# A change to a kernel

A Trainium2 kernel in raw Bass. Each change is traced through the code before it is run; then its result is given, and at the end why.

## The inputs

From the reference program:

~~~python
D_MODEL = 2048
BATCH = 1
SEQ = 256
DEPTH = 1
M_HEADS = 4
M_HEAD_DIM = 256
M_WIDTH = M_HEADS * M_HEAD_DIM
M_CHUNK = 64
M_CONV = 4
A_HEADS = 8
A_HEAD_DIM = 128
A_WIDTH = A_HEADS * A_HEAD_DIM
MOBA_BLOCK = 256
MOBA_TOPK = 3
Q_CHUNK = 16
REL_BUCKETS = 32
REL_MAX_DIST = 128
N_GROUPS = 4
EXP_PER_GROUP = 8
N_EXPERTS = N_GROUPS * EXP_PER_GROUP
TOP_K_IN_GROUP = 2
D_FF_EXPERT = 256
N_BRANCH = 2
RMS_EPS = 1e-6
LN_EPS = 1e-5
IN_COLS = 4 * M_WIDTH + 2 * M_HEADS + 3 * A_WIDTH + N_BRANCH * D_MODEL
kernel_name = 'hybrid_mlstm_moba_hmoe'
_drawn_inputs = setup_inputs
def setup_inputs(seed: int = 0) -> dict:
    key = jax.random.key(seed)
    ks = jax.random.split(key, 20)
    f32 = jnp.float32
    def nrm(k, shape, scale):
        return jax.random.normal(k, shape, f32) * scale
    i_bias = nrm(ks[4], (DEPTH, M_HEADS), 0.1)
    f_bias = jnp.linspace(3.0, 6.0, M_HEADS, dtype=f32)[None, :] + nrm(ks[5], (DEPTH, M_HEADS), 0.1)
    return {
        'x': nrm(ks[0], (BATCH, SEQ, D_MODEL), 1.0),
        'norm1_g': 1.0 + nrm(ks[1], (DEPTH, D_MODEL), 0.02),
        'w_in': nrm(ks[2], (DEPTH, D_MODEL, IN_COLS), D_MODEL ** -0.5),
        'conv_w': nrm(ks[3], (DEPTH, M_CONV, 2 * M_WIDTH), M_CONV ** -0.5),
        'if_bias': jnp.concatenate([i_bias, f_bias], axis=-1),
        'mnorm_g': 1.0 + nrm(ks[6], (DEPTH, M_WIDTH), 0.02),
        'w_branch_m': nrm(ks[7], (DEPTH, M_WIDTH, D_MODEL), M_WIDTH ** -0.5),
        'w_branch_a': nrm(ks[8], (DEPTH, A_WIDTH, D_MODEL), A_WIDTH ** -0.5),
        'w_out': nrm(ks[9], (DEPTH, D_MODEL, D_MODEL), D_MODEL ** -0.5),
        'rel_bias': nrm(ks[10], (REL_BUCKETS, A_HEADS), 0.5),
        'norm2_g': 1.0 + nrm(ks[11], (DEPTH, D_MODEL), 0.02),
        'w_grp': nrm(ks[12], (DEPTH, D_MODEL, N_GROUPS), D_MODEL ** -0.5),
        'b_grp': nrm(ks[13], (DEPTH, N_GROUPS), 0.01),
        'w_exp': nrm(ks[14], (DEPTH, D_MODEL, N_EXPERTS), D_MODEL ** -0.5),
        'b_exp': nrm(ks[15], (DEPTH, N_EXPERTS), 0.01),
        'w1': nrm(ks[16], (DEPTH, N_EXPERTS, D_MODEL, D_FF_EXPERT), D_MODEL ** -0.5),
        'w3': nrm(ks[17], (DEPTH, N_EXPERTS, D_MODEL, D_FF_EXPERT), D_MODEL ** -0.5),
        'w2': nrm(ks[18], (DEPTH, N_EXPERTS, D_FF_EXPERT, D_MODEL), D_FF_EXPERT ** -0.5),
        'final_g': 1.0 + nrm(ks[19], (D_MODEL,), 0.02),
    }
def setup_inputs(seed=0):
    import zlib
    import numpy as np
    out = dict(_drawn_inputs(seed))
    spreads = {}
    factors = {'mnorm_g': 3.285, 'b_grp': 4.928, 'b_exp': 11.581, 'final_g': 8.509, 'norm2_g': 2.76}
    for name, (base, spread) in spreads.items():
        noise = np.random.default_rng([zlib.crc32(name.encode()), seed]).standard_normal(out[name].shape)
        drawn = base * np.exp(spread * noise) if base else spread * noise
        out[name] = __import__('jax').numpy.asarray(drawn.astype(out[name].dtype))
    for name, factor in factors.items():
        out[name] = (out[name] * factor).astype(out[name].dtype)
    return out
~~~

## The kernel

This version passes the check below. Parts that the changes do not touch are left out, as marked.

~~~python
from contextlib import ExitStack, contextmanager
import numpy as np
import concourse.bass as bass
from concourse import mybir
F32 = mybir.dt.float32
F32R = mybir.dt.float32r
I32 = mybir.dt.int32
ALU = mybir.AluOpType
ACT = mybir.ActivationFunctionType
AX = mybir.AxisListType
ds = bass.ds
P = 128
T = 256
TT = T // P
D = 2048
DC = D // P
# ... lines 17 to 22 left out
GROUPS, PER_GROUP = 4, 8
EXPERTS = GROUPS * PER_GROUP
FF = 256
FC = FF // P
# ... lines 27 to 32 left out
COL_GATES = COL_VA + A_WIDTH
UNIT = 256
HALF_K = DC // 2
RAW = 4
# ... lines 37 to 43 stand in the diff
UNITS_VO = 2 * M_WIDTH // UNIT
UNITS_VA = A_WIDTH // UNIT
UNITS_GATES = 2 * D // UNIT
UNITS_BRANCH = D // UNIT
# ... lines 48 to 56 left out
SLOTS = 64
PAIRS = 2 * T
CHUNKS = T // SLOTS
GROUPS_OUT = TT * D // 512
N_PAIRS = EXPERTS // 2
PARTS = 4
PART_K = DC // 2
REV = 384
G1_ROW, CONV_ROW, MN_ROW = 0, DC, DC + CONV * DC
G2_ROW = MN_ROW + M_WIDTH // P
PARAM_ROWS = G2_ROW + DC
# ... lines 68 to 78 left out
class Steps:
    def __init__(self, eng, sem):
        self.eng, self.sem, self.n, self.loops = eng, sem, 0, []
    def done(self, ins):
        ins.then_inc(self.sem, 1)
        self.n += 1
        value = self.n
        for i, per in self.loops:
            value = i * per + value
        self.eng.wait_ge(self.sem, value)
    @contextmanager
    def loop(self, start, end, per):
        entered = self.n
        with self.eng.Fori(start, end) as i:
# ... lines 93 to 97 left out
        self.n = entered + (end - start) * per
def layer(nc, x, norm1_g, w_in, conv_w, if_bias, mnorm_g, w_branch_m, w_branch_a, w_out, rel_bias,
          norm2_g, w_grp, b_grp, w_exp, b_exp, w1, w3, w2, final_g, onehot, out):
    ctx = ExitStack()
    with ctx:
        place = {"at": 2048, "end": 229 * 1000}
        def sb(name, shape, dt=F32, at=None):
            size = int(np.prod(shape[1:])) * 4
            where = place["at"] if at is None else at
            if at is None:
                place["at"] += (size + 31) // 32 * 32
            assert where + size <= place["end"], (name, where + size)
            return nc.alloc_sbuf_tensor_at(name, shape, dt, offset=where)
        def sem(name):
            return ctx.enter_context(nc.semaphore(name))
        KB = 1024
        AT_TOK = place["at"]
        AT_ACT = AT_TOK + 24 * KB
        AT_WRAW = AT_ACT + 32 * KB
        AT_WSPLIT = AT_WRAW + 32 * KB
        AT_GATES = AT_WSPLIT + 32 * KB
# ... lines 119 to 122 left out
        act_split = sb("act_split", [P, DC, 2, T], F32R, at=AT_ACT)
        wraw = sb("wraw", [P, RAW, HALF_K, UNIT], at=AT_WRAW)
        wsplit = sb("wsplit", [P, 2, HALF_K, 2, UNIT], F32R, at=AT_WSPLIT)
        gates = sb("gates", [P, 2 * DC, T], at=AT_GATES)
        xin = sb("xin", [P, TT, D], at=AT_GATES)
        qk = sb("qk", [P, 32, T], at=AT_QK)
        br_split = sb("br_split", [P, DC, 2, T], F32R, at=AT_QK)
        x2 = sb("x2", [P, TT, D], at=AT_TOK)
        xg = sb("xg", [P, DC, PAIRS + SLOTS], at=AT_TOK + 16 * KB)
        w13 = [sb("w13_a", [P, 2, DC, FF], at=AT_GATES), sb("w13_b", [P, 2, DC, FF], at=AT_WRAW)]
        AT_W2 = (place["end"] - 16 * KB) // 32 * 32
# ... lines 134 to 143 left out
        before = sb("before", [P, P])
# ... lines 145 to 197 left out
        brt = sb("brt", [P, GROUPS + EXPERTS])
        sq2 = sb("sq2", [P, TT, UNITS_OUT])
        lr = sb("lr", [P, TT, GROUPS + EXPERTS])
        iota_e = sb("iota_e", [P, EXPERTS])
        AT_HID = place["at"]
        place["at"] += 2 * KB
        iota_c = sb("iota_c", [P, CHUNKS, SLOTS])
        assert place["at"] - 3 * KB - 256 < AT_CONV, "what is written while w_out streams"
        rt = sb("rt", [P, 5, TT, EXPERTS])
        sc = sb("sc", [P, 12, TT])
        table = sb("table", [P, 2, EXPERTS])
        oh = sb("oh", [P, TT, 2, EXPERTS])
        mk = sb("mk", [P, TT, EXPERTS], F32R)
        wt = sb("wt", [P, TT, EXPERTS])
        rank = sb("rank", [P, TT, EXPERTS])
# ... lines 213 to 215 left out
        pos = sb("pos", [P, TT, EXPERTS])
        starts = sb("starts", [P, EXPERTS, CHUNKS])
        starts_i = sb("starts_i", [1, EXPERTS, CHUNKS], I32)
        most_i = sb("most_i", [1, 1], I32)
        AT_SEL = place["at"]
        sel = sb("sel", [P, TT, PAIRS], F32R)
        rms_diag = sb("rms_diag", [P, TT, P])
        assert place["at"] <= AT_W2
        xe = [sb("xe_a", [P, DC, SLOTS], at=AT_QK), sb("xe_b", [P, DC, SLOTS], at=AT_QK + 4 * KB)]
        xe_first = sb("xe_first", [P, DC, SLOTS], at=AT_TOK + 52 * KB)
# ... lines 226 to 240 left out
        ps = ctx.enter_context(nc.psum_tensor("ps", [P, 8, 512], F32))
        rev_dram = nc.dram_tensor("rev_dram", (A_HEADS, REV), F32, kind="Internal").ap()
        x_loaded = [sem("x_loaded_0"), sem("x_loaded_1")]
        par_loaded, late_loaded = sem("par_loaded"), sem("late_params_loaded")
        ident_ready, consts = sem("ident_ready"), sem("consts_ready")
        raw_loaded = [sem(f"raw_loaded{i}") for i in range(RAW)]
        rounded, split, used, acc_free = sem("rounded"), sem("split"), sem("used"), sem("acc_free")
        dve_s, pool_s = sem("dve_step"), sem("pool_step")
        squares, normed, turned, hi_ready, bank_free = (sem(n) for n in (
            "squares", "normed", "turned", "hi_ready", "bank_free"))
        param_turned, param_ready, wif_hi, wif_ready = (sem(n) for n in (
            "param_turned", "param_ready", "wif_hi", "wif_ready"))
        rev_summed, rev_ready, rev_stored, flip_loaded = (sem(n) for n in (
            "rev_summed", "rev_ready", "rev_stored", "bias_loaded"))
        conv_ready, conv_sig, first_tap, silu_done = (sem(n) for n in (
            "conv_ready", "conv_sigmoid", "first_tap", "silu_done"))
        if_products, if_copied, if_summed, absf_ready, expf_ready, onef_ready, lnf_ready, ls_ready, cum_summed, aa_ready = (
 sem(n) for n in ("if_products", "if_copied", "if_summed", "absf_ready", "expf_ready", "onef_ready", "lnf_ready",
                             "ls_ready", "cum_summed", "aa_ready"))
        aa_turned, aaT_ready, aa_spread, negM_ready, negM_turned, negMT_ready, mt_ready, expm_ready = (
            sem(n) for n in ("aa_turned", "aaT_ready", "aa_spread", "negM_ready", "negM_turned",
                             "negMT_ready", "mt_ready", "expm_ready"))
        o_ready, staged = sem("o_sigmoid_ready"), sem("staged")
        logits, scores, decay_arg, decay_exp = (sem(n) for n in (
            "logits_summed", "scores_summed", "decay_arg", "decay_exp"))
        negmax, prob_exp, prob_ready, scored_ready = (sem(n) for n in (
            "negmax_ready", "prob_exp", "prob_ready", "scored_ready"))
        prob_turned, num_summed, probT_ready, hm_ready, ha_summed, hm_turned, br_hi, br_lo = (
            sem(n) for n in ("prob_turned", "num_summed", "probT_ready", "hm_ready", "ha_summed",
                             "hm_turned", "branch_hi", "branch_lo"))
        root_go, root_done, gate_sig, y_sum, y_hi, y_ready = (sem(n) for n in (
            "root_go", "root_done", "gate_sigmoid", "y_sum", "y_hi", "y_ready"))
        x2_loaded, x2_ready, moe_par, iotas = (sem(n) for n in (
            "x2_loaded", "x2_ready", "expert_params_loaded", "iotas_ready"))
        squares2, x2_turned, x2T_ready, routed, wrt_ready = (sem(n) for n in (
            "squares2", "x2_turned", "x2T_ready", "router_summed", "router_weights_ready"))
        x2hi_ready, x2lo_ready = sem("x2hi_ready"), sem("x2lo_ready")
        lg_summed, lg_ready = sem("logits_by_expert_summed"), sem("logits_by_expert_copied")
        gexp_go, gexp_done, mk_ready, rank_summed, sel_ready, xg_summed, xg_act, xg_dve, tab_ready = (
            sem(n) for n in ("group_exp_go", "group_exp_done", "chosen_ready", "rank_summed",
                             "selection_ready", "gathered", "gathered_even", "gathered_odd",
                             "table_ready"))
        w13_loaded = [[sem(f"{w}_loaded_{h}") for h in ("first", "second")] for w in ("w1", "w3")]
        w2_loaded = [sem(f"w2_loaded{slot}") for slot in range(2)]
        w2_last = [sem(f"w2_last_piece{n}_loaded") for n in range(4)]
        xe_ready, h_parts, sg_ready, hid_ready, hid_turned, hidT_ready, y_summed, ys_ready = (
            sem(n) for n in ("xe_ready", "hidden_parts", "hidden_sigmoid", "hid_ready", "hid_turned",
                             "hidT_ready", "ye_summed", "ye_ready"))
        rms_diag_ready, rms_summed, rank_read, x2_whole, x2_final, sel_first, w3_last = (sem(n) for n in (
            "rms_diag_ready", "rms_row_summed", "ranks_and_rms_row_read", "x2_whole", "x2_final", "first_choice_marked",
# ... lines 291 to 296 stand in the diff
        out_right = [sem("out_right_0"), sem("out_right_1")]
        dve_x = sem("dve_expert_step")
        win_v = w_in.rearrange("(h k p) n -> p h k n", h=2, p=P)
        wout_v = w_out.rearrange("(h k p) n -> p h k n", h=2, p=P)
# ... lines 301 to 304 left out
        w1_v = w1.rearrange("e (p c) f -> p e c f", c=DC)
        w3_v = w3.rearrange("e (p c) f -> p e c f", c=DC)
# ... lines 307 to 310 left out
            return bank.rearrange("p (a n) -> p n a", a=2)
        tail_groups = [(0, 0), (1, 0), (0, 1), (1, 1), (0, 2), (1, 2), (0, 3), (1, 3)]
        tail_banks = (6, 7, 0, 1)
        LAST_COLUMNS = 5
# ... lines 315 to 321 stand in the diff
            with eng.If(most < SLOTS + 1):
                experts(1)
            with eng.Else():
                experts(CHUNKS)
            eng.end_ifs()
        @contextmanager
        def passes(eng, chunks, steps=None, per=0):
            if chunks == 1:
                yield 0
            elif steps is None:
                with eng.Fori(0, chunks) as c:
                    yield c
            else:
                with steps.loop(0, chunks, per) as c:
# ... lines 336 to 338 left out
        def _(sp):
            for t in range(TT):
                sp.dma_start(xin[:, t], x_v[:, t]).then_inc(x_loaded[t], 16)
            def load(slot, src, half):
                if half is not None:
                    sp.wait_ge(split, half + (1 - RAW))
                sp.dma_start(wraw[:, slot], src).then_inc(raw_loaded[slot], 16)
            def pair(col, half):
                for q in range(PAIR_HALVES):
                    load(q, win_v[:, q % 2, :, ds(col + (q // 2) * UNIT, UNIT)],
                         None if half is None else half + q)
            def pairs(start, units, col, unit):
                with sp.Fori(start, units // 2) as i:
                    pair(i * (2 * UNIT) + col, i * PAIR_HALVES + 2 * unit)
            pair(COL_QK, None)
            sp.dma_start(wif_raw[:], w_in[:, COL_IF:COL_QA].rearrange("(k p) n -> p k n", p=P)).then_inc(late_loaded, 16)
            sp.dma_start(ifb[:], if_bias.partition_broadcast(P)).then_inc(late_loaded, 16)
            sp.dma_start(relb[:], rel_bias).then_inc(late_loaded, 16)
            sp.dma_start(onehot_s[:], onehot).then_inc(late_loaded, 16)
            sp.dma_start(g2T[:], norm2_g.rearrange("(p c) -> p c", c=DC)).then_inc(late_loaded, 16)
            pairs(1, UNITS_QK, COL_QK, 0)
            sp.wait_ge(rev_ready, 1)
            sp.dma_start(rev_dram, rev[:]).then_inc(rev_stored, 16)
            sp.wait_ge(rev_stored, 16)
            for h in range(A_HEADS):
                sp.dma_start(bias_at[:, h], bass.AP(tensor=rev_dram.tensor, offset=h * REV + 1,
# ... lines 365 to 369 left out
            with sp.Fori(0, UNITS_BRANCH // 2) as i:
# ... lines 371 to 373 left out
            sp.wait_ge(br_lo, M_HEADS + 1)
            sp.dma_start(x2[:], x_v).then_inc(x2_loaded, 16)
            for q in range(PAIR_HALVES):
                load(q, wout_v[:, q // 2, :, (q % 2) * UNIT:(q % 2 + 1) * UNIT], 2 * UNIT_OUT + q)
            with sp.Fori(1, UNITS_OUT // 2) as i:
# ... lines 379 to 381 left out
            def load_part(b, e, part):
                w, h = divmod(part, 2)
                load_steps(b, e, w, h * PART_K, (h + 1) * PART_K, w13_loaded[w][h])
            def load_steps(b, e, w, first, end, loaded):
                sp.dma_start(w13[b][:, w, first:end], (w1_v, w3_v)[w][:, e, first:end]).then_inc(loaded, 16)
            def load_rows(slot, b, e):
                sp.dma_start(w2s[slot][b][:], w2_v[:, e]).then_inc(w2_loaded[slot], 16)
            sp.wait_ge(y_ready, UNITS_BRANCH + 1)
            for part in range(PARTS):
                load_part(0, 0, part)
            load_rows(0, 0, 0)
            for part in range(PARTS):
                sp.wait_ge(split, HALVES - 3 + part)
                load_part(1, 1, part)
            sp.wait_ge(used, HALVES - 1)
            load_rows(0, 1, 1)
            sp.wait_ge(used, HALVES)
            load_rows(1, 1, 3)
            sp.wait_ge(routed, 1)
            sp.wait_ge(x2lo_ready, UNITS_OUT)
            load_rows(1, 0, 2)
            def experts(chunks):
                def parts_done(i, part):
                    sp.wait_ge(h_parts, (i - 1) * (PARTS * chunks) + (PARTS * (chunks - 1) + part + 2))
                def next_hidden(i):
                    for w, w_v in enumerate((w1_v, w3_v)):
                        parts_done(i, 2 * w + 1)
                        for b in range(2):
                            sp.dma_start(w13[b][:, w], w_v[:, ds(i * 2 + b, 1)]).then_inc(w13_loaded[w][0], 16)
                def rows_free(i):
                    sp.wait_ge(y_summed, (i - 2) * (4 * chunks) + (4 * chunks + 1))
                def next_rows(i, slot):
# ... lines 414 to 423 stand in the diff
                    next_rows(i + 1, (i + 1) % 2)
                next_hidden(HALF_LEAD - 1)
                for i in range(HALF_LEAD, NO_LEAD):
                    rows_free(i)
# ... lines 428 to 430 left out
                with sp.Fori(NO_LEAD // 2, N_PAIRS // 2 - 1) as j:
# ... lines 432 to 434 left out
                for part in range(PARTS):
                    parts_done(LAST - 1, part)
                    for b in range(2):
                        load_part(b, 2 * (LAST - 1) + b, part)
                next_rows(LAST - 1, 0)
                for part in range(PARTS - 1):
                    parts_done(LAST, part)
                    for b in range(2):
                        load_part(b, 2 * LAST + b, part)
                parts_done(LAST, PARTS - 1)
                for first, loaded in ((DC // 2, w13_loaded[1][1]), (DC * 3 // 4, w3_last)):
                    for b in range(2):
                        load_steps(b, 2 * LAST + b, 1, first, first + DC // 4, loaded)
                rows_free(LAST)
                for n in range(4):
                    cols = slice(n * 512, (n + 1) * 512)
                    for b in range(2):
                        sp.dma_start(w2s[1][b][:, :, cols], w2_v[:, 2 * LAST + b, :, cols]).then_inc(w2_last[n], 16)
                load_final_g(chunks)
            def load_final_g(chunks):
                sp.wait_ge(xe_ready, EXPERTS * chunks)
                sp.dma_start(fin_g[:], final_g.partition_broadcast(P)).then_inc(fing_loaded, 16)
            by_most(sp, experts)
            quarter = D // 4
            for t, first, end, ready, count in ((1, 0, 1, out_left[1], 1), (1, 1, 2, out_left[1], 2), (0, 0, 2, out_left[0], 1),
                                                (1, 2, 4, out_right[1], 2), (0, 2, 4, out_right[0], 2)):
                cols = slice(first * quarter, end * quarter)
                sp.wait_ge(ready, count)
                sp.dma_start(out_v[:, t, cols], fin[:, t, cols]).then_inc(out_stored, 16)
            sp.wait_ge(out_stored, 16 * 5)
        @block.gpsimd
        def _(pool):
            steps = Steps(pool, pool_s)
            for primed in (silu_done, hm_turned, ha_summed, br_lo, y_sum, y_ready, x2_ready, h_parts,
# ... lines 469 to 507 left out
            pool.iota(iota_e[:], pattern=[[1, EXPERTS]], base=-SLOTS, channel_multiplier=0,
                      allow_small_or_imprecise_dtypes=True)
            pool.iota(iota_s[:], pattern=[[1, PAIRS]], base=0, channel_multiplier=0,
                      allow_small_or_imprecise_dtypes=True).then_inc(iotas, 1)
            root(22, TT, M_HEADS + 3)
# ... lines 513 to 518 stand in the diff
                cols = slice(n * 512, (n + 1) * 512)
                pool.tensor_tensor(x2g[:, t, cols], x2[:, t, cols], fin_g[:, cols], ALU.mult).then_inc(x2g_ready, 1)
            root(42, TT, M_HEADS + 4)
        @block.scalar
        def _(act):
# ... lines 524 to 531 left out
            def round_half(q, turn, half):
                act.wait_ge(raw_loaded[q % RAW], turn)
                if half is not None:
# ... lines 535 to 540 left out
            for g in range(DC // 2):
                if g % (DC // 4) == 0:
                    round_half(g // (DC // 4), 16, None)
# ... lines 544 to 638 left out
            act.dma_start(wrt[:, :, GROUPS:GROUPS + EXPERTS], w_exp.rearrange("(c p) n -> p c n", p=P)).then_inc(moe_par, 16)
# ... lines 640 to 644 left out
            def out_unit(i, u, end=False):
                n = i * 2 + u
                cols = ds(i * (2 * UNIT) + u * UNIT, UNIT)
                if not (end and u == 1):
# ... lines 649 to 651 left out
                if not end:
                    round_one(UNIT_OUT, 2 * u + 4, i)
                act.wait_ge(x2_ready, n + 2)
                if end and u == 1:
                    x2T_copy(u, n)
                act.activation(x2hi[:, :, cols], x2u[:, u], ACT.Copy).then_inc(x2hi_ready, 1)
                if end and u == 1:
# ... lines 659 to 669 left out
            out_unit(UNITS_OUT // 2 - 1, 0, end=True)
            out_unit(UNITS_OUT // 2 - 1, 1, end=True)
            act.wait_ge(gexp_go, 1)
            for t in range(TT):
                last = act.activation(rt[:, 4, t, 0:GROUPS], lr[:, t, 0:GROUPS], ACT.Exp, bias=sc[:, 1, t:t + 1],
                                      accum_out=sc[:, 2, t:t + 1])
            last.then_inc(gexp_done, 1)
            act.wait_ge(gexp_go, 2)
            act.activation(sc[:, 6], sc[:, 5], ACT.Exp).then_inc(gexp_done, 1)
            for c in range(0, DC, 2):
                act.wait_ge(xg_summed, c + 1)
                act.activation(xg[:, c, 0:PAIRS], ps[:, gather_bank(c)], ACT.Copy, scale=g2T[:, c:c + 1]).then_inc(xg_act, 1)
            def silu_and_turn(s):
                act.wait_ge(h_parts, s * PARTS + 3)
                act.wait_ge(slots_ready, s + 2)
                act.wait_ge(hid_ready, s + 1)
                act.activation(sg[:], ps[:, 0, 0:FF], ACT.Sigmoid, scale=slot_rms[:, 0:1]).then_inc(sg_ready, 1)
                act.wait_ge(hid_turned, s + 2)
                act.wait_ge(y_summed, s * 4 + 1)
# ... lines 689 to 700 stand in the diff
                        silu_and_turn(s)
                        ys_round(s, 0, 2)
                        ys_round(s, 2, 4)
                if chunks == 1:
# ... lines 705 to 712 left out
            def final_squares(groups):
                for g in groups:
                    t, n = tail_groups[g]
                    cols = slice(n * 512, (n + 1) * 512)
# ... lines 717 to 726 left out
            scaled(0, slice(0, D // 2)).then_inc(out_left[0], 1)
            scaled(0, slice(D // 2, D * 3 // 4)).then_inc(out_right[0], 1)
        @block.tensor
        def _(pe):
# ... lines 731 to 738 left out
            for g in range(DC // 2):
                if g == DC // 2 - 1:
# ... lines 741 to 747 left out
            def channel_half(banks, q, first, last_half, chunk_ready=None):
                w = wsplit[:, q % 2]
                for b in range(2):
                    for k in range(HALF_K):
# ... lines 752 to 754 left out
                        pe.matmul(banks[b], w[:, k, 0, b * P:(b + 1) * P], a, start=first and k == 0,
# ... lines 756 to 761 left out
            def token_half_in_place(banks, q, first, last_half):
                w = wsplit[:, q % 2]
                for t in range(TT):
                    for k in range(HALF_K):
                        a = act_of(q, k)
                        hi, lo = (a[:, part, t * P:(t + 1) * P] for part in range(2))
                        pe.matmul(banks[t][:, 0:UNIT], hi, w[:, k, 0], start=first and k == 0, stop=False)
# ... lines 769 to 772 left out
            def token_half(banks, q, first, last_half, rows_half=None):
                rows_half = q % 2 if rows_half is None else rows_half
                w = wsplit[:, q % 2]
                for t in range(TT):
                    for k in range(HALF_K):
                        a = act_of(rows_half, k)
                        pe.matmul(banks[t], a[:, 0, t * P:(t + 1) * P], w[:, k], start=first and k == 0,
# ... lines 780 to 783 left out
            def half(kind, q, half_no, unit_no, bank=0):
                pe.wait_ge(split, half_no + 1)
                if q % 2 == 0 and unit_no is not None:
# ... lines 787 to 885 left out
            def branch_pair(i):
                for q in range(PAIR_HALVES):
# ... lines 888 to 891 left out
                    for b in range(2):
                        bank = ps[:, 4 * (1 - q // 2) + 2 * (q % 2) + b]
                        for k in range(HALF_K):
                            a = br_split[:, (q % 2) * HALF_K + k]
                            hi, lo = (w[:, k, part, b * P:(b + 1) * P] for part in range(2))
# ... lines 897 to 906 left out
            n_r = GROUPS + EXPERTS
# ... lines 908 to 921 left out
            def out_pair(i, end=False):
                for u in range(2):
                    kind = token_half_in_place if end and u == 1 else token_half
# ... lines 925 to 941 left out
            out_pair(UNITS_OUT // 2 - 1, end=True)
# ... lines 943 to 952 left out
            pe.matmul(ps[:, 1, 0:EXPERTS], before_r[:], mk[:, 0], start=True, stop=True)
            pe.matmul(ps[:, 1, EXPERTS:2 * EXPERTS], ones_r[:], mk[:, 0], start=True, stop=False)
            pe.matmul(ps[:, 1, EXPERTS:2 * EXPERTS], before_r[:], mk[:, 1], start=False, stop=True)
            for t in range(TT):
                last = pe.matmul(ps[:, 1, 2 * EXPERTS:3 * EXPERTS], ones_r[:], mk[:, t], start=t == 0, stop=t == TT - 1)
# ... lines 958 to 966 left out
            parts = [part[:].rearrange("p t (q c) -> p t c q", c=DC) for part in (x2hi, x2lo)]
            def gather(c, t):
                for k, part in enumerate(parts):
                    last = pe.matmul(ps[:, gather_bank(c)], part[:, t, c], sel[:, t], start=t == 0 and k == 0,
                                     stop=t == TT - 1 and k == 1)
                if t == TT - 1:
# ... lines 973 to 986 stand in the diff
                pe.wait_ge(hidT_ready, s + 1)
                for t in range(TT):
# ... lines 989 to 1004 stand in the diff
                        if isinstance(i, int) and i == LAST and w == 1 and k == DC * 3 // 4:
                            pe.wait_ge(w3_last, 32)
                        for b in range(2):
                            last = pe.matmul(ps[b * SLOTS:(b + 1) * SLOTS, 2 * w, 0:FF], operands[b][:, k], w13[b][:, w, k],
                                             start=k == 0, stop=k == DC - 1)
                    last.then_inc(h_parts, 1)
                    if part == 0:
# ... lines 1012 to 1017 stand in the diff
                pe.wait_ge(slots_ready, s + 2)
                for f in range(FC):
                    last = pe.transpose(ps[:, 1, f * P:(f + 1) * P], hid[:, f * P:(f + 1) * P], ident[:])
                last.then_inc(hid_turned, 1)
            def rows(load_no, s, slot, ns=range(4)):
                pe.wait_ge(hidT_ready, s + 2)
                pe.wait_ge(ys_ready, s * 2 + 1)
                if load_no is not None:
                    pe.wait_ge(w2_loaded[slot], load_no * 32 + 32)
                for n in ns:
                    if load_no is None:
                        pe.wait_ge(w2_last[n], 32)
                    for f in range(FC):
                        for b in range(2):
                            last = pe.matmul(ps[b * SLOTS:(b + 1) * SLOTS, 2 + n],
                                             hidT[:, f, b * SLOTS:(b + 1) * SLOTS],
# ... lines 1034 to 1041 left out
            def scatter(s, half, groups):
                for g in groups:
                    if g % 4 == 0:
                        pe.wait_ge(ys_ready, s * 2 + (g // 4 + 2))
# ... lines 1046 to 1051 stand in the diff
                            s = i * chunks + c
                            hidden(i, s, xe)
# ... lines 1054 to 1060 stand in the diff
                    pair_in_chunks(LAST - 2, N_PAIRS // 2 - 2, 1)
# ... lines 1062 to 1070 stand in the diff
                    turn(i)
                    scatter(i - 1, half, (6, 7))
                with pe.Fori(0, N_PAIRS // 2 - 2) as j:
                    hidden_and_scatter(j * 2 + 1, 0)
# ... lines 1075 to 1099 left out
        def _(dve):
# ... lines 1101 to 1137 left out
            for c in range(DC):
# ... lines 1139 to 1148 left out
            def conv_pair(i, steps):
                for u in range(2):
# ... lines 1151 to 1162 left out
                    for j in range(1, CONV):
                        for b in range(2):
                            tap = params[:, ds(i * 4 + (CONV_ROW + j * DC + 2 * u + b), 1)]
# ... lines 1166 to 1430 left out
            GMAX, GNEG, GSUM, EMAX, E2MAX, E_DIFF, E_EXP, FIRST, W_1, W_2 = range(10)
            def by_token(row, n):
                return sc[:, row].unsqueeze(2).to_broadcast([P, TT, n])
            def first_of(chosen, values, top, n):
                iota_n = iota_e[:, 0:n].unsqueeze(1).to_broadcast([P, TT, n])
                for t in range(TT):
                    last = dve.scalar_tensor_tensor(rt[:, 1, t, 0:n], values[:, t], sc[:, top, t:t + 1], iota_e[:, 0:n],
                                                    ALU.is_ge, ALU.mult)
                steps.done(last)
                steps.done(dve.tensor_reduce(sc[:, FIRST], rt[:, 1, :, 0:n], AX.X, ALU.min))
                steps.done(dve.tensor_tensor(chosen, iota_n, by_token(FIRST, n), ALU.is_equal))
# ... lines 1442 to 1450 left out
            steps.done(dve.tensor_reduce(sc[:, GMAX], g_log, AX.X, ALU.max))
            first_of(rt[:, 2, :, 0:GROUPS], g_log, GMAX, GROUPS)
            steps.done(dve.tensor_scalar(rt[:, 2, :, 0:GROUPS], rt[:, 2, :, 0:GROUPS], -MASKED, MASKED, ALU.mult, ALU.add))
            for t in range(TT):
                last = dve.tensor_tensor(rt[:, 0, t].rearrange("p (g e) -> p g e", g=GROUPS),
                                         e_log[:, t].rearrange("p (g e) -> p g e", g=GROUPS),
                                         rt[:, 2, t, 0:GROUPS].unsqueeze(2).to_broadcast([P, GROUPS, PER_GROUP]), ALU.add)
            steps.done(last)
            steps.done(dve.tensor_reduce(sc[:, EMAX], rt[:, 0], AX.X, ALU.max))
            dve.tensor_scalar(sc[:, GNEG], sc[:, GMAX], -1.0, None, ALU.mult).then_inc(gexp_go, 1)
            first_of(oh[:, :, 0], rt[:, 0], EMAX, EXPERTS)
            steps.done(dve.scalar_tensor_tensor(rt[:, 0], oh[:, :, 0], 2 * MASKED, rt[:, 0], ALU.mult, ALU.add))
            steps.done(dve.tensor_reduce(sc[:, E2MAX], rt[:, 0], AX.X, ALU.max))
            dve.tensor_tensor(sc[:, E_DIFF], sc[:, E2MAX], sc[:, EMAX], ALU.subtract).then_inc(gexp_go, 1)
            first_of(oh[:, :, 1], rt[:, 0], E2MAX, EXPERTS)
            dve.tensor_tensor(mk[:], oh[:, :, 0], oh[:, :, 1], ALU.add).then_inc(mk_ready, 1)
# ... lines 1467 to 1472 left out
            ranks = ps[:, 1, 0:2 * EXPERTS].rearrange("p (t e) -> p t e", t=TT)
            steps.done(dve.tensor_tensor_scan(table[:, 1, 1:], ones[:, 0:EXPERTS - 1], ps[:, 1, 2 * EXPERTS:3 * EXPERTS - 1],
                                              0.0, ALU.mult, ALU.add))
            steps.done(dve.tensor_tensor(pos[:], ranks, table[:, 1:2].to_broadcast([P, TT, EXPERTS]), ALU.add))
            for k in range(2):
                last = dve.tensor_tensor(rt[:, k], oh[:, :, k], pos[:], ALU.mult)
            steps.done(last)
            steps.done(dve.tensor_reduce(stat[:, 44:48], rt[:, 0:2].rearrange("p k t e -> p (k t) e"), AX.X, ALU.add))
            for t in range(TT):
                dve.tensor_scalar(sel[:, t], iota_s[:], stat[:, 44 + t:45 + t], None, ALU.is_equal).then_inc(sel_first, 1)
                if t == 1:
                    dve.tensor_copy(rank[:], ranks)
                    dve.tensor_copy(table[:, 0], ps[:, 1, 2 * EXPERTS:3 * EXPERTS])
                    dve.wait_ge(rms_summed, 1)
                    dve.tensor_copy(rms_row[:], ps[:, 0, 0:T]).then_inc(rank_read, 1)
# ... lines 1488 to 1509 stand in the diff
                for c in range(first, end, 2):
                    dve.wait_ge(xg_summed, c + 1)
                    dve.tensor_scalar(xg[:, c, 0:PAIRS], ps[:, gather_bank(c)], g2T[:, c:c + 1], None, ALU.mult).then_inc(xg_dve, 1)
                dve.wait_ge(xg_act, end // 2)
                dve.wait_ge(xg_dve, end // 2)
            def make_x2():
                for t in range(TT):
                    dve.tensor_tensor(x2[:, t], x2hi[:, t].bitcast(F32), x2lo[:, t].bitcast(F32), ALU.add).then_inc(x2_whole, 1)
                dve.wait_ge(x2_whole, TT)
            def copy_tokens(starts_at, s):
                dve.wait_ge(h_parts, s * PARTS + 1)
                for b, at in enumerate(starts_at):
                    dve.tensor_copy(xe[b][:], xg[:, :, ds(at, SLOTS)]).then_inc(xe_ready, 1)
            def make_mix(i, c, s):
                dve.wait_ge(mix_turned, s + 1)
                dve.wait_ge(iotas, 2)
                for b in range(2):
                    for t in range(TT):
                        last = dve.tensor_scalar(mix[:, t, b * SLOTS:(b + 1) * SLOTS],
                                                 iota_c[:, ds(c, 1)].rearrange("p c s -> p (c s)"),
                                                 rank[:, t, ds(i * 2 + b, 1)], wt[:, t, ds(i * 2 + b, 1)],
                                                 ALU.is_equal, ALU.mult)
                last.then_inc(mix_ready, 1)
            def slots(s, half, free_at=None):
                dve.wait_ge(mix_turned, s + 2)
                if free_at is not None:
# ... lines 1536 to 1539 left out
                steps_x.done(dve.scalar_tensor_tensor(sg[:], turned_mix, 0.0, rms_row[:], ALU.is_gt, ALU.mult,
                                                      accum_out=slot_rms[:, 0:1]))
                dve.tensor_tensor(slot_both[:], slot_rms[:], slot_w[:], ALU.mult).then_inc(slots_ready, 1)
            def gate(s):
                dve.wait_ge(sg_ready, s + 1)
                dve.wait_ge(slots_ready, s + 2)
                steps_x.done(dve.scalar_tensor_tensor(sg[:], ps[:, 0, 0:FF], slot_rms[:, 0:1], sg[:], ALU.mult, ALU.mult))
            def up(s):
                dve.wait_ge(h_parts, s * PARTS + (PARTS + 1))
                dve.wait_ge(hid_turned, s + 1)
                dve.scalar_tensor_tensor(hid[:].rearrange("p (j q) -> p q j", j=FC),
                                         ps[:, 2, 0:FF].rearrange("p (q j) -> p q j", j=FC), slot_both[:, 0:1],
                                         sg[:].rearrange("p (q j) -> p q j", j=FC), ALU.mult, ALU.mult).then_inc(hid_ready, 1)
            def ys_split_part(rounded_at, n, end):
                dve.wait_ge(ys_rounded, rounded_at)
                dve.tensor_tensor(ys_lo[n // 2][:, n % 2 * 512:(n % 2 + end - n) * 512],
                                  ps[:, 2 + n:2 + end].rearrange("p a n -> p (a n)"),
                                  ys_hi[:, n * 512:end * 512].bitcast(F32), ALU.subtract).then_inc(ys_ready, 1)
# ... lines 1558 to 1574 left out
            def final_squares(groups):
                for g in groups:
                    t, n = tail_groups[g]
                    cols = slice(n * 512, (n + 1) * 512)
                    dve.wait_ge(x2_final, g + 1)
                    dve.scalar_tensor_tensor(fin[:, t, cols], x2[:, t, cols], 1.0, x2[:, t, cols], ALU.mult, ALU.mult,
# ... lines 1581 to 1587 stand in the diff
                        with steps_x.loop(0, chunks, 2) as c:
                            s = i * chunks + c
                            copy_tokens(starts_of(i, c), s)
                            make_mix(i, c, s)
# ... lines 1592 to 1594 left out
                            ys_split(s)
                            add(s, range(GROUPS_OUT))
                    dve.wait_ge(added, N_PAIRS * chunks * GROUPS_OUT + 1)
                    dve.memset(spare[:], 0.0).then_inc(x2_final, GROUPS_OUT)
# ... lines 1599 to 1612 stand in the diff
                def pair(i, half):
                    ys_split(i - 1)
                    slots(i, half, (i - 1) * GROUPS_OUT + 1)
                    add(i - 1, (0, 1, 2, 3))
# ... lines 1617 to 1619 left out
                with steps_x.loop(0, N_PAIRS // 2 - 1, 4) as j:
                    for n in (1, 2):
# ... lines 1622 to 1624 left out
                        make_mix(i + 1, 0, i + 1)
# ... lines 1626 to 1641 left out
            for n in range(2):
                cols = slice(n * 512, (n + 1) * 512)
                dve.tensor_scalar(fin[:, 1, cols], x2g[:, 1, cols], stat[:, 43:44], None, ALU.mult).then_inc(out_left[1], 1)
            dve.wait_ge(x2_final, GROUPS_OUT)
            for t, n in ((1, 2), (1, 3), (0, 3)):
                cols = slice(n * 512, (n + 1) * 512)
# ... lines 1648 to 1668 left out
~~~

## The check

Each version is built for the chip and then run in the instruction-level simulator with its race detector on. The run must end, and the outputs must be finite and agree with the reference within bounds. A version can fail by a data race, a semaphore race, a deadlock, NaN or inf, wrong values, a read of memory that it has not written, or a refusal by the build. The simulator fills memory that was never written with NaN and refuses most reads of bytes that still belong to an earlier tile. The race detector takes semaphore waits and drains, with what follows from them, as order. Queue order serves between TensorE's matmuls and transposes, except in the row-tile case below; on another engine it does not order a compute instruction's write after an earlier compute instruction's read, whatever the distance. It also counts as data races, when nothing orders them, two engines on one PSUM bank and 32-partition quadrant, reads included; two matmuls from different row tiles of one tiling mode into one bank and quadrant; and two Pool instructions in which different Q7 cores both read or both write the same 16 partitions, the cores being counted from each operand's start partition. A wait on an engine's compute instruction covers its earlier compute instructions. Most reads of SBUF or PSUM bytes last written under another tensor's name are refused, padding included.

## Change 1, to the kernel above

~~~diff
--- before.py
+++ after.py
@@ -37,7 +37,7 @@
 PAIR_HALVES = 4
 WARM = 24
 WARM_ROUTE, WARM_SELECT = 18, 6
-EARLY = 12
+AHEAD, QUARTER = 5, 4
 HALF_LEAD, NO_LEAD = 5, 8
 UNITS_QK = 2 * M_WIDTH // UNIT
 UNITS_QKA = 2 * A_WIDTH // UNIT
@@ -291,6 +291,9 @@
             "w3_last_quarter_loaded"))
         mix_ready, mix_turned, slots_ready, scattered, added, ys_rounded = (sem(n) for n in (
             "mix_ready", "mix_turned", "slots_ready", "scattered", "added", "ye_rounded"))
+        first_used, xe_first_ready, pad_zeroed = (sem(n) for n in (
+            "first_pair_quarters_used", "first_pair_second_rows_ready", "gathered_rows_pad_zeroed"))
+        w13_first = [sem("w1_pair_1_even_quarters_loaded"), sem("w3_pair_1_even_quarters_loaded")]
         fing_loaded, squares3, squares_total, out_stored, x2g_ready = (sem(n) for n in (
             "final_g_loaded", "squares3", "squares_total", "out_stored", "x2g_ready"))
         out_left = [sem("out_left_0"), sem("out_left_1")]
@@ -315,7 +318,7 @@
         DVE_SQUARES = (0, 2, 7)
         LAST = N_PAIRS - 1
         def gather_bank(c):
-            return (c + 2) % 8 if c < 14 else c - 12
+            return 3 + c % AHEAD
         def by_most(eng, experts):
             eng.wait_ge(tab_ready, 1)
             most = eng.value_load(most_i[0:1, 0:1], min_val=0, max_val=T)
@@ -414,10 +417,26 @@
                     rows_free(i)
                     for b in range(2):
                         load_rows(slot, b, ds(i * 2 + b, 1))
-                for part in range(PARTS):
-                    parts_done(1, part)
+                def pair_1_quarter(w, q):
                     for b in range(2):
-                        load_part(b, 2 + b, part)
+                        load_steps(b, 2 + b, w, q * QUARTER, (q + 1) * QUARTER, w13_loaded[w][q // 2] if q % 2 else w13_first[w])
+                if chunks > 1:
+                    for part in range(PARTS):
+                        w, h = divmod(part, 2)
+                        parts_done(1, part)
+                        for q in (2 * h, 2 * h + 1):
+                            pair_1_quarter(w, q)
+                else:
+                    for n, (w, q) in enumerate(((0, 0), (0, 1), (0, 2), (1, 0))):
+                        sp.wait_ge(first_used, n + 1)
+                        pair_1_quarter(w, q)
+                    parts_done(1, 1)
+                    pair_1_quarter(0, 3)
+                    for n, q in ((5, 1), (6, 2)):
+                        sp.wait_ge(first_used, n)
+                        pair_1_quarter(1, q)
+                    parts_done(1, 3)
+                    pair_1_quarter(1, 3)
                 next_rows(2, 0)
                 for i in range(2, HALF_LEAD - 1):
                     next_hidden(i)
@@ -513,6 +532,7 @@
             pool.wait_ge(routed, 1)
             pool.iota(iota_c[:], pattern=[[SLOTS, CHUNKS], [1, SLOTS]], base=0,
                       channel_multiplier=0, allow_small_or_imprecise_dtypes=True).then_inc(iotas, 1)
+            pool.memset(xg[:, :, PAIRS:], 0.0).then_inc(pad_zeroed, 1)
             pool.wait_ge(fing_loaded, 16)
             for g, (t, n) in enumerate(tail_groups[:LAST_COLUMNS]):
                 pool.wait_ge(x2_final, g + 1)
@@ -689,12 +709,12 @@
                 act.activation(hidT[:].rearrange("p f n -> p (f n)"), ps[:, 1, 0:FC * P], ACT.Copy).then_inc(hidT_ready, 1)
                 act.wait_ge(scattered, s * GROUPS_OUT + 1)
             def ys_round(s, n, end):
+                act.wait_ge(x2_whole, TT)
                 act.wait_ge(y_summed, s * 4 + (end + 1))
                 act.activation(ys_hi[:, n * 512:end * 512], ps[:, 2 + n:2 + end].rearrange("p a n -> p (a n)"),
                                ACT.Copy).then_inc(ys_rounded, 1)
             def experts(chunks):
                 act.activation(spare[:], ident[:, 0:1], ACT.Sigmoid)
-                act.wait_ge(x2_whole, TT)
                 with act.Fori(0, N_PAIRS if chunks > 1 else LAST) as i:
                     with passes(act, chunks) as c:
                         s = i * chunks + c
@@ -973,14 +993,13 @@
                     last.then_inc(xg_summed, 1)
             for t in range(TT):
                 pe.wait_ge(sel_ready, t + 1)
-                for c in range(8):
-                    if t == 0 and c == 6:
-                        pe.wait_ge(rank_read, 1)
+                for c in range(AHEAD):
                     gather(c, t)
-            for c in range(8, DC):
-                pe.wait_ge((xg_act, xg_dve)[c % 2], (c - (8 if c < 14 else 6)) // 2 + 1)
-                for t in range(TT):
-                    gather(c, t)
+            def gather_chunks(first, end):
+                for c in range(first, end):
+                    pe.wait_ge((xg_act, xg_dve)[(c - AHEAD) % 2], (c - AHEAD) // 2 + 1)
+                    for t in range(TT):
+                        gather(c, t)
             def turn_mix(s):
                 pe.wait_ge(mix_ready, s + 1)
                 pe.wait_ge(slots_ready, s + 1)
@@ -989,16 +1008,10 @@
                     last = pe.transpose(ps[:, 1, (FC + t) * P:(FC + t + 1) * P], mix[:, t], ident[:])
                 last.then_inc(mix_turned, 1)
             def hidden(i, s, operands, between=((), (), (), ())):
-                first = operands[1] is xe_first
-                if not first:
-                    pe.wait_ge(xe_ready, s * 2 + 2)
+                pe.wait_ge(xe_ready, s * 2 + 2)
                 pe.wait_ge(hid_ready, s + 1)
                 for part in range(PARTS):
                     w, h = divmod(part, 2)
-                    if first and part < 2:
-                        pe.wait_ge(xg_act, (EARLY, DC)[part] // 2)
-                        pe.wait_ge(xg_dve, (EARLY, DC)[part] // 2)
-                        pe.wait_ge(xe_ready, part + 1)
                     second_halves = {0: 32, LAST - 1: 96, LAST: 128}.get(i, 64) if isinstance(i, int) else 64
                     pe.wait_ge(w13_loaded[w][h], second_halves if h else i * 32 + 32)
                     for k in range(h * PART_K, (h + 1) * PART_K):
@@ -1012,6 +1025,33 @@
                         turn_mix(s)
                     for more in between[part]:
                         more()
+            def first_quarter(w, q):
+                if w == 0:
+                    pe.wait_ge(xg_act, (q + 1) * QUARTER // 2)
+                    pe.wait_ge(xg_dve, (q + 1) * QUARTER // 2)
+                    if q < 3:
+                        pe.wait_ge(xe_first_ready, q + 1)
+                    else:
+                        pe.wait_ge(xe_ready, 2)
+                pe.wait_ge(w13_loaded[w][q // 2], 32)
+                for k in range(q * QUARTER, (q + 1) * QUARTER):
+                    for b, rows_of in enumerate((xg[:, :, 0:SLOTS], xe_first)):
+                        last = pe.matmul(ps[b * SLOTS:(b + 1) * SLOTS, 2 * w, 0:FF], rows_of[:, k], w13[b][:, w, k],
+                                         start=k == 0, stop=k == DC - 1)
+                if q < 3:
+                    last.then_inc(first_used, 1)
+                else:
+                    last.then_inc(h_parts, 2)
+            def first_hidden():
+                for q, end in ((0, 6), (1, 10), (2, 14)):
+                    gather_chunks(end - QUARTER if q else AHEAD, end)
+                    first_quarter(0, q)
+                turn_mix(0)
+                gather_chunks(14, DC)
+                first_quarter(1, 0)
+                first_quarter(0, 3)
+                for q in range(1, 4):
+                    first_quarter(1, q)
             def turn(s):
                 pe.wait_ge(hid_ready, s + 2)
                 pe.wait_ge(hidT_ready, s + 1)
@@ -1046,6 +1086,7 @@
                     pe.wait_ge(added, s * GROUPS_OUT + max(1, g))
                     scatter_group(6 + g % 2, half, *group_place(g)).then_inc(scattered, 1)
             def experts(chunks):
+                pe.wait_ge(rank_read, 1)
                 if chunks > 1:
                     def pair_in_chunks(i, load_no, slot):
                         with pe.Fori(0, chunks) as c:
@@ -1054,7 +1095,10 @@
                             turn(s)
                             rows(load_no, s, slot)
                             scatter(s, 0, range(GROUPS_OUT))
+                    gather_chunks(AHEAD, DC)
                     pair_in_chunks(0, 0, 0)
+                    for w in range(2):
+                        pe.wait_ge(w13_first[w], 64)
                     with pe.Fori(0, N_PAIRS // 2 - 2) as j:
                         pair_in_chunks(j * 2 + 1, j, 1)
                         pair_in_chunks(j * 2 + 2, j + 1, 0)
@@ -1062,9 +1106,11 @@
                     pair_in_chunks(LAST - 1, N_PAIRS // 2 - 1, 0)
                     pair_in_chunks(LAST, None, 1)
                     return
-                hidden(0, 0, (xg[:, :, 0:SLOTS], xe_first))
+                first_hidden()
                 turn(0)
                 rows(0, 0, 0)
+                for w in range(2):
+                    pe.wait_ge(w13_first[w], 64)
                 def hidden_and_scatter(i, half):
                     hidden(i, i, xe, [[lambda groups=groups: scatter(i - 1, half, groups)]
                                       for groups in ((0, 1), (2, 3), (), (4, 5))])
@@ -1488,22 +1534,22 @@
                 dve.wait_ge(sel_first, t + 1)
                 dve.scalar_tensor_tensor(sel[:, t], iota_s[:], stat[:, 46 + t:47 + t], sel[:, t].bitcast(F32),
                                          ALU.is_equal, ALU.add).then_inc(sel_ready, 1)
-            dve.wait_ge(gexp_done, 2)
-            steps.done(dve.tensor_scalar(sc[:, W_1], sc[:, E_EXP], 1.0, None, ALU.add))
-            steps.done(dve.tensor_tensor(sc[:, W_1], sc[:, W_1], sc[:, GSUM], ALU.mult))
-            steps.done(dve.reciprocal(sc[:, W_1], sc[:, W_1]))
-            steps.done(dve.tensor_tensor(sc[:, W_2], sc[:, W_1], sc[:, E_EXP], ALU.mult))
-            steps.done(dve.tensor_tensor(wt[:], oh[:, :, 0], by_token(W_1, EXPERTS), ALU.mult))
-            steps.done(dve.tensor_tensor(rt[:, 3], oh[:, :, 1], by_token(W_2, EXPERTS), ALU.mult))
-            dve.tensor_tensor(wt[:], wt[:], rt[:, 3], ALU.add)
             dve.tensor_reduce(stat[:, 35:36], table[:, 0], AX.X, ALU.max)
             for c in range(CHUNKS):
                 last = dve.tensor_scalar(starts[:, :, c], table[:, 1], float(c * SLOTS), float(PAIRS), ALU.add, ALU.min)
             steps.done(last)
             dve.tensor_copy(starts_i[:], starts[0:1])
             dve.tensor_copy(most_i[:], stat[0:1, 35:36]).then_inc(tab_ready, 1)
-            dve.memset(xg[:, :, PAIRS:], 0.0)
             steps_x = Steps(dve, dve_x)
+            def weights():
+                dve.wait_ge(gexp_done, 2)
+                steps_x.done(dve.tensor_scalar(sc[:, W_1], sc[:, E_EXP], 1.0, None, ALU.add))
+                steps_x.done(dve.tensor_tensor(sc[:, W_1], sc[:, W_1], sc[:, GSUM], ALU.mult))
+                steps_x.done(dve.reciprocal(sc[:, W_1], sc[:, W_1]))
+                steps_x.done(dve.tensor_tensor(sc[:, W_2], sc[:, W_1], sc[:, E_EXP], ALU.mult))
+                steps_x.done(dve.tensor_tensor(wt[:], oh[:, :, 0], by_token(W_1, EXPERTS), ALU.mult))
+                steps_x.done(dve.tensor_tensor(rt[:, 3], oh[:, :, 1], by_token(W_2, EXPERTS), ALU.mult))
+                steps_x.done(dve.tensor_tensor(wt[:], wt[:], rt[:, 3], ALU.add))
             def starts_of(i, c, experts=(0, 1)):
                 return [dve.value_load(starts_i[0:1, ds(i * 2 + b, 1), ds(c, 1)], min_val=0, max_val=PAIRS) for b in experts]
             def gathered(first, end):
@@ -1581,7 +1627,9 @@
                                              accum_out=sq2[:, t, n:n + 1]).then_inc(squares3, 1)
             def experts(chunks):
                 steps_x.n = 0
+                dve.wait_ge(pad_zeroed, 1)
                 if chunks > 1:
+                    weights()
                     gathered(1, DC)
                     make_x2()
                     with steps_x.loop(0, N_PAIRS, 2 * chunks) as i:
@@ -1599,14 +1647,21 @@
                     final_squares(DVE_SQUARES)
                     return
                 second, = starts_of(0, 0, (1,))
-                gathered(1, EARLY)
-                dve.tensor_copy(xe_first[:, 0:EARLY], xg[:, 0:EARLY, ds(second, SLOTS)]).then_inc(xe_ready, 1)
-                gathered(EARLY + 1, DC)
-                dve.tensor_copy(xe_first[:, EARLY:], xg[:, EARLY:, ds(second, SLOTS)]).then_inc(xe_ready, 1)
-                make_mix(0, 0, 0)
-                make_x2()
+                for q in range(4):
+                    gathered(q * QUARTER + 1, (q + 1) * QUARTER)
+                    ks = slice(q * QUARTER, (q + 1) * QUARTER)
+                    copy = dve.tensor_copy(xe_first[:, ks], xg[:, ks, ds(second, SLOTS)])
+                    if q < 3:
+                        copy.then_inc(xe_first_ready, 1)
+                    else:
+                        copy.then_inc(xe_ready, 2)
+                    if q == 0:
+                        weights()
+                    if q == 1:
+                        make_mix(0, 0, 0)
                 slots(0, 0)
                 gate(0)
+                make_x2()
                 up(0)
                 copy_tokens(starts_of(1, 0), 1)
                 make_mix(1, 0, 1)
~~~

### Trace

1. The hunks in order.
 - Constants: `EARLY` goes; `AHEAD, QUARTER = 5, 4` comes.
 - Semaphores: `first_used`, `xe_first_ready`, `pad_zeroed` and the pair `w13_first` are added.
 - `gather_bank(c)` becomes `3 + c % AHEAD`, so banks 3 to 7.
 - SP: pair 1's w1/w3 load in quarters, odd ones on `w13_loaded[w][q // 2]`, even ones on `w13_first[w]`.
 - Pool: takes over the memset of `xg[:, :, PAIRS:]`.
 - ACT: the `x2_whole` wait moves from the head of `experts` into `ys_round`.
 - PE: only chunks 0 to 4 are gathered up front. The rest goes through `gather_chunks`, and `first_hidden` interleaves it with quarters of pair 0. `rank_read` is awaited at the head of `experts`.
 - DVE: the seven weight instructions leave their place before `tensor_reduce(stat[:, 35:36], table[:, 0], ...)` and become `weights()` on `steps_x`. The pad memset goes, `xe_first` is copied in quarters, and `make_x2` moves after `gate(0)`.

2. Gather banks. `gather(c)` reuses the bank of c-5 and waits on the reader of c-5 at `(c - AHEAD) // 2 + 1`.
 - c=5: ACT 1 (chunk 0). c=6: DVE 1 (chunk 1). c=10: DVE 3 (chunk 5). c=15: DVE at (10-5)//2... recomputed: c-5=10 is even, so ACT, 10//2+1=6, which is chunk 10.
 - Each count names the copy that freed the bank. Bank 0 and bank 1 hold the rms row and ranks; `pe.wait_ge(rank_read, 1)` stands before `first_hidden` and covers both DVE reads.

3. Does the interleaving hang? PE does gather 5, then `first_quarter(0, 0)`, which needs `xg_act` 2, `xg_dve` 2 and `xe_first_ready` 1.
 - DVE's q=0 needs chunks 1 and 3, and ACT's chunks 0 and 2; all are gathered up front.
 - Middle trip: gathers 6 to 9, then quarter 1 with counts 4 and 4. DVE's q=1 needs chunks 5 and 7, both gathered.
 - Next come gathers 10 to 13 and quarter 2 (6 and 6), then `turn_mix(0)`, fed by `make_mix` after q=1. Its `slots_ready` threshold of 1 was already met at s=0 in the earlier order.
 - Last: gathers 14 and 15, `first_quarter(1, 0)`, then `(0, 3)` with 8 and 8 and `xe_ready` 2. No cycle appears.

4. SP counts. `first_used` rises in the order (0,0), (0,1), (0,2), (1,0), (1,1), (1,2), giving 1 to 6, which matches the SP waits 1 to 4, 5 and 6.
 - `parts_done(1, 1)` is 0+3 = 3. With h_parts primed at 1 and +2 from (0,3), 3 is reached exactly there. `parts_done(1, 3)` is 5, reached after (1,3).
 - For pair 1, `w13_first[w]` gets 4 × 16 = 64, and PE waits 64. `w13_loaded[w][0]` reaches 64 with q=1, and `[w][1]` reaches 64 with q=3, as `hidden(1, ...)` asks.

5. PSUM use after the gathers: `rows(0, 0, 0)` writes banks 2 to 5. PE has waited `xg_act` 8 and `xg_dve` 8 by then, so the gather readers are finished. `silu_and_turn` reads bank 0 at h_parts 3, after (0,3), while PE goes on in bank 2. These are distinct banks.

6. Pool memset: a 4-byte SBUF write, legal on Pool. DVE's `wait_ge(pad_zeroed, 1)` precedes every `xg` slice at a dynamic start. `xg` overlaps `act_split`; Pool first waits `routed`. What PE issues before that increment is in omitted lines, so this is not decided here.

7. The removed block on DVE. The waits that leave with it are `dve.wait_ge(gexp_done, 2)` and six `steps.done(...)`. Which reads leaned on them?
 - The code just before, in order at t=1: `dve.tensor_scalar(sel[:, t], ...).then_inc(sel_first, 1)` (value 2), `dve.tensor_copy(rank[:], ranks)`, `dve.tensor_copy(table[:, 0], ps[:, 1, 2 * EXPERTS:3 * EXPERTS])`, `dve.wait_ge(rms_summed, 1)`, the `rms_row` copy with `rank_read`, `dve.wait_ge(sel_first, 2)`, then the second `sel` write with `sel_ready`.
 - The next instruction is now `dve.tensor_reduce(stat[:, 35:36], table[:, 0], AX.X, ALU.max)`.

8. Does any wait order the write of `table[:, 0]` before that read?
 - `sel_first` = 2 is posted by the instruction before the copy, so the wait covers only what precedes the copy.
 - `rms_summed` comes from PE's row sum. The printed `rank_read` wait in PE comes later and feeds nothing DVE awaits here.
 - `rank_read` is incremented after the copy, but DVE does not wait on it. `sel_ready` is not awaited by DVE either.
 - Line numbers leave no hidden line: after the omitted stretch ending at 1472, the `rms_row` copy is line 1487 and the hunk starts at 1488.
 - Before the change, the first `steps.done(...)` of the weights waited for a DVE instruction later than the copy and so covered it. That wait now sits in `weights()`, after `tab_ready`.

9. Could queue order rescue it? The Trainium skill's VectorE page says the pipeline flush between DVE ops is not a visibility fence, and a same-engine read-after-write needs a semaphore. It also reports that one intervening DVE op removed the stale read on silicon. Two ops intervene here, so values would probably be right, but the detector takes only waits and drains as order. The kernel itself awaits `xg_dve` before DVE reads `xg`, and `x2_whole` after `make_x2`. The pair at `table[:, 0]` has no such wait, and it runs on every schedule.

10. Neighbours of the same move. `starts` reads `table[:, 1]`, whose scan was closed by `steps.done`. The `rank` and `rms_row` copies are covered by the `steps.done(last)` after `starts`, before `make_mix` and `slots`. `weights()` awaits each step, including the last, before `make_mix` reads `wt`. Only `table[:, 0]` is exposed.

11. `make_x2` later: `slots(0, 0)` writes `sg` and ACT may write `sg` before `x2_whole`. Its address against `x2hi` and `x2lo` is in omitted lines; left open. `ys_hi` still waits for `x2_whole`.

12. Weighing. Counts, banks and the hang question close. The certain fault is the DVE read of `table[:, 0]` with nothing ordering it after the DVE write. It comes ahead of `tab_ready` and so ahead of all the new expert code. The forecast is a data race reported on that tensor.

Verdict before the run: it fails with a data race (chance of passing: 8 in 100).

### Result

The version failed with a data race.

~~~text
RaceCondition: Single-core race (core 0)
READ(table_129) without proper synchronization with prior op WRITE(table_129) which is DVE instruction #614, but this READ is only synchronized with DVE instructions through #612.
Prior Instruction I-7614 : DVE TensorCopy out=[dt.float32@table_129_set:[[64, 128], [1, 32]]] in=[dt.float32@ps_set+576:[[4096, 128], [1, 32]]] 
Current Instruction I-7619 : DVE TensorReduce out=[dt.float32@stat_78_set+35:[[64, 128], [1, 1]]] in=[dt.float32@table_129_set:[[64, 128], [1, 32]]] op=AluOpType.max axis=AxisListType.X 
~~~

## Trying a fix

Step 8 found it. `table_129` is `table`: I-7614, DVE #614, copies `ps` counts into `table[:, 0]`, and I-7619 reduces them into `stat[:, 35:36]` with order only through #612. A repair must make DVE await #614 or later, or put an explicit drain between the copy and the reduce; `rank_read`, posted by the following `rms_row` copy, already covers #614.

~~~diff
--- before.py
+++ after.py
@@ -1535,4 +1535,5 @@
                 dve.scalar_tensor_tensor(sel[:, t], iota_s[:], stat[:, 46 + t:47 + t], sel[:, t].bitcast(F32),
                                          ALU.is_equal, ALU.add).then_inc(sel_ready, 1)
+            dve.wait_ge(rank_read, 1)
             dve.tensor_reduce(stat[:, 35:36], table[:, 0], AX.X, ALU.max)
             for c in range(CHUNKS):
~~~

The `rms_row` copy follows the `table[:, 0]` copy on DVE, so waiting for its `rank_read` increment orders both before the reduce. It is posted before the new wait and depends on nothing after it, so no cycle or count changes. The remaining risk is a hidden fault in left-out placements: `make_mix` now runs while later gathers still read `sel`, and `make_x2` runs later. Those are more likely sound than not. Chance of passing: 77 in 100.

The patched version passed the check.

The run confirms the patched version under this check, with the left-out placements that the forecast only guessed at; it was not run on a chip. The patch cures the fault with a completion wait and keeps every part of the change. `steps.done(...)` around the `table[:, 0]` copy would also order the pair, not tried here.

## Why change 1 failed

The check's text decides the case: semaphore waits and drains order a DVE read after a DVE write, and queue order on DVE does not. Before the change, the first `steps.done(...)` of the weights stood between the `table[:, 0]` copy and the reduce. It waited for a DVE instruction later than the copy, and so protected the read. The change moved it into `weights()`, which runs after the reduce.

On a chip, the VectorE page says a same-engine read-after-write needs a semaphore, yet reports that one intervening DVE op removed the stale read. Here the `rms_row` copy and the second `sel` write intervene, so harm is unlikely; not run on a chip.

The trace in hindsight. The forecast was right. Step 8 decided it by walking the waits between the copy and the reduce, and its conclusion holds. One detail of it is off: `sel_first` = 2 is posted not by the instruction before the `table[:, 0]` copy but by the one before that, #612, with the `rank` copy between them. Recounted: seven weight instructions with six `steps.done`, thresholds 3 and 5 for `parts_done`, 64 on each `w13_first`, and two intervening ops all hold.

Step 3 rested on `slots_ready` being primed, and steps 6 and 11 left the `xg` pad write and the late `make_x2` open because lines are left out. The patched version keeps all three and passes, which settles them for the simulator only.

To carry over. When a block of DVE instructions with completion waits is moved away, take each DVE read that follows the old place and find its last DVE writer, and take each DVE write there and find the earlier DVE reads and writes of its bytes. Check that a remaining wait covers the earlier instruction, by naming it or a later one, directly or through another engine's wait, or that a drain does. A wait that covers only instructions before the writer does not order the read.
